# A change to a kernel

A Trainium2 kernel in raw Bass. Each change is traced through the code before it is run; then its result is given, and at the end why.

## The inputs

From the reference program:

~~~python
D_MODEL = 1024
BATCH = 1
SEQ = 1024
DEPTH = 1
MEM_LEN = 256
EXPAND = 2
D_MIX = EXPAND * D_MODEL
GLA_HEADS = 4
GLA_HEAD_K = 128
GLA_HEAD_V = 256
GLA_KEY_WIDTH = GLA_HEADS * GLA_HEAD_K
GLA_VAL_WIDTH = GLA_HEADS * GLA_HEAD_V
GLA_LOWRANK = 16
GLA_GATE_TAU = 16.0
HGRN_HEADS = 4
HGRN_HEAD_DIM = 128
HGRN_WIDTH = HGRN_HEADS * HGRN_HEAD_DIM
LB_FLOOR = 1e-30
XATTN_HEADS = 4
XATTN_HEAD_DIM = 128
XATTN_WIDTH = XATTN_HEADS * XATTN_HEAD_DIM
SPLIT_SIZES = (GLA_KEY_WIDTH, GLA_KEY_WIDTH, GLA_VAL_WIDTH, GLA_LOWRANK,
               HGRN_WIDTH, HGRN_WIDTH, HGRN_WIDTH,
               XATTN_WIDTH,
               D_MIX)
D_IN_PROJ = 6160
CHUNK = 16
NORM_EPS = 1e-6
PLE_DIM = 256
CHUNK_2 = 128
A_GROUPS = 8
A_GROUP_DIM = D_MODEL // A_GROUPS
A_WIDTH = A_GROUPS * A_GROUP_DIM
B_HEADS = 8
B_QK_DIM = 64
B_V_DIM = 2 * B_QK_DIM
B_QK_WIDTH = B_HEADS * 2 * B_QK_DIM
B_WIDTH = B_HEADS * B_V_DIM
Q_BLOCK = 128
ROPE_THETA = 10000.0
LN_EPS = 1e-5
RMS_EPS = 1e-5
def setup_inputs(seed=0):
    out = dict(first_inputs(seed))
    for name, value in second_inputs(seed + 1).items():
        if name != "x":
            out[name + "_2"] = value
    return out
def setup_inputs(seed=0):
    import zlib
    import numpy as np
    out = dict(_drawn_inputs(seed))
    spreads = {}
    factors = {'gla_b_gate': 3.449,
     'a_ln_g_2': 35.718,
     'a_ln_b_2': 64.0,
     'a_b_s_2': 8.0,
     'b_lam_q1_2': 3.693,
     'b_lam_k1_2': 8.0,
     'b_lam_q2_2': 64.0,
     'b_lam_k2_2': 64.0,
     'b_subln_g_2': 8.0}
    for name, (base, spread) in spreads.items():
        noise = np.random.default_rng([zlib.crc32(name.encode()), seed]).standard_normal(out[name].shape)
        drawn = base * np.exp(spread * noise) if base else spread * noise
        out[name] = __import__('jax').numpy.asarray(drawn.astype(out[name].dtype))
    for name, factor in factors.items():
        out[name] = (out[name] * factor).astype(out[name].dtype)
    return out
~~~

## The kernel

This version passes the check below. Parts that the changes do not touch are left out, as marked.

~~~python
from contextlib import ExitStack
import concourse.bass as bass
import concourse.mybir as mybir
import numpy as np
F32 = mybir.dt.float32
F32R = mybir.dt.float32r
I32 = mybir.dt.int32
ACT = mybir.ActivationFunctionType
ALU = mybir.AluOpType
AX = mybir.AxisListType
P = 128
TOK = 1024
D = 1024
KT = D // P
NT = TOK // P
HALF = 512
CB = 256
# ... lines 18 to 29 left out
LAM_INIT = 0.2
ALPHA = 2.0 ** 0.25
NEG = -1e30
# ... lines 33 to 38 stand in the diff
ROWS2 = GB + D
VA, QH, KH, VH, PG = 0, D, 2 * D, 3 * D, 4 * D
NORM, MEMN, GLAB, HLB, GLAN, HGN, XAN, SUBG, E1, E2, ROOT = 0, 8, 16, 20, 24, 26, 27, 28, 29, 30, 31
def build(nc, I, out):
# ... lines 43 to 48 left out
    mixT = dram("mixT", [2 * D, TOK])
    x2_dram = dram("x2_dram", [TOK, D])
    feat2 = dram("feat2", [ROWS2, TOK])
    tok2 = dram("tok2", [TOK, 5 * D])
    ybT = dram("ybT", [D, TOK])
    prodA = dram("prodA", [D, TOK])
    prodB = dram("prodB", [D, TOK])
    ctx = ExitStack()
    with ctx:
        def sb(name, shape, dt=F32, where=ctx):
            return where.enter_context(nc.sbuf_tensor(name, shape, dt))
        def sem(name):
            return ctx.enter_context(nc.semaphore(name))
        ident = sb("ident", [P, P])
# ... lines 63 to 68 left out
        small = sb("small", [P, 64])
# ... lines 70 to 110 left out
        with ExitStack() as own:
            X = sb("X", [P, NT, D], F32, own)
            fill = sb("fill", [P, 2, TOK], F32, own)
            bc = sb("bc", [P, 2, D], F32, own)
            xj = sb("xj", [P, D], F32, own)
            with ExitStack() as part:
                fterm = sb("fill_terms", [P, 4, TOK], F32, part)
# ... lines 118 to 120 left out
        with ExitStack() as own:
            sv = sb("sm_v", [P, D], F32, own)
            svn = sb("sm_vn", [P, D], F32, own)
            su = sb("sm_u", [P, 8, P], F32, own)
            sz = sb("sm_z", [P, 8, P], F32, own)
# ... lines 126 to 131 left out
        with ExitStack() as own:
# ... lines 133 to 142 left out
            dg = sb("da_gate", [P, TOK], F32, own)
            dy = sb("da_y", [P, TOK], F32, own)
            don = sb("da_on", [P, 2, P], F32, own)
# ... lines 146 to 152 left out
            dlam = sb("da_lam", [P, 8], F32, own)
        def bank(n, count=1):
# ... lines 155 to 158 left out
        ps_6, ps_7 = bank(6)[:, 0, :], bank(7)[:, 0, :]
        ps_fill = [ps_a[:, 0, :], ps_a[:, 1, :], ps_b[:, 0, :], ps_b[:, 1, :]]
        credits = {}
        def credited(name, engine, credit):
            s = sem(name)
# ... lines 164 to 168 left out
        w_loaded = [sem("w_loaded0"), sem("w_loaded1")]
        w_high = sem("w_high")
        w_split = credited("w_split", "pool", 2)
        tile_done = credited("tile_done", "pe", 8)
        tile_out = credited("tile_out", "act", 2)
        stored = [credited(f"stored{n}", "act", 16) for n in range(SLOTS)]
        phase = sem("phase")
        fill_in = [sem("fill_in0"), sem("fill_in1")]
        fill_tp = sem("fill_tp")
        fill_hi = sem("fill_hi")
        fill_lo = sem("fill_lo")
        step = sem("step")
# ... lines 181 to 193 left out
        class Segment:
            g, u = 0, 0
            def __init__(self, n, form, func, dest, at, scale=1.0):
                self.n, self.form, self.func, self.dest, self.at, self.scale = n, form, func, dest, at, scale
                self.place(Segment.g, Segment.u, 2, 0)
                Segment.g += n
                Segment.u += n if func is not None else 0
                self.u_end = Segment.u
            def place(self, g, u, stride, it0):
                self.first, self.stride = g, stride
                self.g0, self.u0, self.at0 = g - it0 * stride, u - it0 * stride, self.at - it0 * 2 * CB
        def alternate(segs, it0):
            g, u = segs[0].first, segs[0].u0
            for n, s in enumerate(segs):
                s.place(g + 2 * n, u + 2 * n, 2 * len(segs), it0)
            return segs
        Segment.g = Segment.u = 0
        gemm1 = [
            Segment(2, "F", ACT.Copy, feat1, Q1, P ** -0.5),
            Segment(2, "F", ACT.Copy, feat1, K1),
            Segment(4, "F", ACT.Copy, feat1, HQ),
            Segment(4, "T", ACT.Copy, tok1, 0),
            Segment(2, "T", ACT.Copy, tok1, D),
            Segment(2, "F", ACT.Copy, feat1, XQ),
            Segment(8, "F", ACT.Silu, feat1, GATE),
        ]
        gemm_out = [[Segment(4, "T", None, None, 0)] for h in range(2)]
        gemm2 = [
# ... lines 222 to 236 stand in the diff
                sp.wait_ge(w_split, pair * 2 + (b + 1))
# ... lines 238 to 251 stand in the diff
            act.wait_ge(tile_done, it * (4 * s.stride) + (4 * (s.g0 + b) + 12))
            act.wait_ge(w_loaded[b], it * (8 * s.stride) + (s.g0 // 2 + 2) * 16)
            nc.scalar.activation(w_hi[b][:], w_raw[:, b, :, :], ACT.Copy).then_inc(w_high, 1)
        PARTS = 4
        def gemm_part(pe, s, it, b, i, part):
            if part == 0:
                if i == 0:
                    pe.wait_ge(w_split, it * s.stride + (s.g0 + b + 3))
                pe.wait_ge(tile_out, it * (4 * s.stride) + (4 * (s.g0 + b) + i + 1))
            if s.form == "F":
                f, h = i // 2, i % 2
                for k in range(part * KT // PARTS, (part + 1) * KT // PARTS):
                    wh, wl = [x[b][:, k, f * P:(f + 1) * P] for x in (w_hi, w_lo)]
                    ah, al = [x[:, k, h * HALF:(h + 1) * HALF] for x in (at_hi, at_lo)]
                    nc.tensor.matmul(ps_gemm[i % 2], wh, ah, start=(k == 0), stop=False)
                    nc.tensor.matmul(ps_gemm[i % 2], wh, al, start=False, stop=False)
                    last = nc.tensor.matmul(ps_gemm[i % 2], wl, ah, start=False, stop=(k == KT - 1))
            else:
                for n in range(part * 2 * KT // PARTS, (part + 1) * 2 * KT // PARTS):
                    j, k = n // KT, n % KT
                    t = 2 * i + j
                    o = ps_gemm[i % 2][:, j * CB:(j + 1) * CB]
                    wh, wl = [x[b][:, k, :] for x in (w_hi, w_lo)]
                    ah, al = [x[:, k, t * P:(t + 1) * P] for x in (at_hi, at_lo)]
                    nc.tensor.matmul(o, ah, wh, start=(k == 0), stop=False)
                    nc.tensor.matmul(o, ah, wl, start=False, stop=False)
                    last = nc.tensor.matmul(o, al, wh, start=False, stop=(k == KT - 1))
            if part == PARTS - 1:
                last.then_inc(tile_done, 1)
# ... lines 281 to 287 left out
        def evacuate(act, s, it, b, i):
            t = 4 * (s.g0 + b) + i
            act.wait_ge(tile_done, it * (4 * s.stride) + (t + 9))
            act.wait_ge(stored[i], it * (16 * s.stride) + (s.u0 + b + 1) * 16)
            nc.scalar.activation(stage[:, i, :], ps_gemm[i % 2], s.func, scale=s.scale).then_inc(tile_out, 1)
            if s.form == "F":
                row = it * (2 * CB) + (s.at0 + b * CB + (i // 2) * P)
                to = s.dest[bass.ds(row, P), (i % 2) * HALF:(i % 2 + 1) * HALF]
                of = stage[:, i, :]
            else:
                col = it * (2 * CB) + (s.at0 + b * CB)
                to = s.dest[2 * i * P:2 * (i + 1) * P, bass.ds(col, CB)].rearrange("(t p) n -> p t n", p=P)
                of = stage[:, i, :].rearrange("p (t n) -> p t n", t=2)
            act.wait_ge(tile_out, it * (4 * s.stride) + (t + 3))
            act.dma_start(to, of).then_inc(stored[i], 16)
        def gemm_act(act, segs):
            for s in segs:
                with act.Fori(0, s.n // 2) as it:
                    for b in range(2):
                        if s.func is not None:
                            for i in range(4):
# ... lines 309 to 322 stand in the diff
                    for b in range(2):
                        for i in range(4):
                            dve.wait_ge(tile_done, it * 8 + (4 * (s.g0 + b) + i + 9))
                            x = X[:, 2 * i:2 * i + 2, bass.ds(it * (2 * CB) + (s.at0 + b * CB), CB)]
                            nc.vector.tensor_tensor(x, ps_gemm[i % 2].rearrange("p (t n) -> p t n", t=2), x,
                                                    ALU.add).then_inc(tile_out, 1)
        def all_stored(eng, segs):
            for n in range(SLOTS):
                eng.wait_ge(stored[n], 16 * (segs[-1].u_end + 1))
        def all_products(eng, segs):
            eng.wait_ge(tile_done, 4 * (segs[-1].first + segs[-1].n) + 8)
        consts_in, mem_ld, ss_done, rs_done = (sem(n) for n in ("consts_in", "mem_ld", "ss_done", "rs_done"))
        x_ld = [sem(f"x_ld{t}") for t in range(NT)]
        memw_ld = [sem("memw_ld0"), sem("memw_ld1")]
        scaled, mem_tp, mem_ev, mem_prod, mem_out = (
            sem(n) for n in ("scaled", "mem_tp", "mem_ev", "mem_prod", "mem_out"))
        def p0_sp(sp):
            sp.dma_start(mem_in[:], I["mem"].rearrange("(t p) d -> p t d", p=P)).then_inc(mem_ld, 16)
            for to, of in ((ident, "ident"), (cols, "cols"), (causal, "causal"), (w_up, "w_up")):
# ... lines 342 to 353 left out
        def p0_act(act):
            junk = stage[:].rearrange("p (a b) n -> p a (b n)", a=2)
            for t in range(MT + NT):
# ... lines 357 to 359 left out
                nc.scalar.activation(junk[:, t % 2], mem_in[:, t, :] if t < MT else x0[:, t - MT, :], ACT.Square,
                                     scale=D ** -0.5, accum_out=small[:, t:t + 1]).then_inc(ss_done, 1)
# ... lines 362 to 370 left out
            for b in range(2):
                act.wait_ge(w_loaded[b], 16)
                nc.scalar.activation(w_hi[b][:], w_raw[:, b, :, :], ACT.Copy).then_inc(w_high, 1)
# ... lines 374 to 437 left out
        gl_ld, gl_high, gl_low, gl_prod, gl_out = (sem(n) for n in ("gl_ld", "gl_high", "gl_low", "gl_prod", "gl_out"))
        z_prod, z_in, g_act, g_dve, g_st, k_st = (sem(n) for n in ("z_prod", "z_in", "g_act", "g_dve", "g_st", "k_st"))
        hf_ld = sem("hf_ld")
        lb_act, lb_dve = sem("lb_act"), sem("lb_dve")
# ... lines 442 to 467 left out
        def p1_act(act):
            act.wait_ge(gl_ld, 16)
            nc.scalar.activation(gl_hi[:], gl_raw[:], ACT.Copy).then_inc(gl_high, 1)
            for h in range(2):
                act.wait_ge(gl_prod, h + 1)
                nc.scalar.activation(glrT[:, h * HALF:(h + 1) * HALF], ps_b[0:16, h, :], ACT.Copy).then_inc(gl_out, 1)
# ... lines 474 to 510 left out
        def p1_dve(dve):
# ... lines 512 to 531 left out
            for h in range(HEADS):
# ... lines 533 to 550 left out
                nc.vector.tensor_copy(small[:, 0:1], small[:, 16:17]).then_inc(g_dve, 1)
        r_const, r_in, r_in_v, r_in_g = (sem(n) for n in ("r_const", "r_in", "r_in_v", "r_in_g"))
        r_b, r_D, r_E = (sem(n) for n in ("r_b", "r_D", "r_E"))
        r_Z = credited("r_Z", "pool", 16)
        r_sc = credited("r_sc", "pe", 1)
        r_kt = sem("r_kt")
        r_kTe = credited("r_kTe", "act", 1)
        r_kv = sem("r_kv")
# ... lines 559 to 562 left out
        r_ss, r_rs = sem("r_ss"), sem("r_rs")
# ... lines 564 to 622 left out
        def p2_dve(dve):
            dve.wait_ge(r_const, 32)
            for h0, nv, _ in groups():
                with dve.Fori(0, HEADS) as it:
                    for hf in range(2):
# ... lines 628 to 648 left out
                        for cc in range(CH):
                            c = 4 * hf + cc
                            h8 = 8 * h0 + c
                            if c < NT - 1:
# ... lines 653 to 656 left out
                                else:
                                    nc.vector.scalar_tensor_tensor(rS[:, 0:nv * P], rS[:, 0:nv * P], rdec[:, c:c + 1],
                                                                   ps_6[:, 0:nv * P], ALU.mult, ALU.add).then_inc(r_S, 1)
# ... lines 660 to 665 left out
                            for v in range(nv):
                                tok = slice(cc * P, (cc + 1) * P)
# ... lines 668 to 681 left out
        def p2_act(act):
            for h0, nv, scale in groups():
                with act.Fori(0, HEADS) as it:
                    for hf in range(2):
# ... lines 686 to 699 left out
                        for cc in range(CH):
# ... lines 701 to 703 left out
                            nc.scalar.activation(rjunk[:, 0:nv * P], ps_b[:, 1, 0:nv * P], ACT.Square,
                                                 scale=(nv * P) ** -0.5, accum_out=small[:, c:c + 1]).then_inc(r_ss, 1)
# ... lines 706 to 709 left out
                            nc.scalar.activation(ron[:, c % 2, 0:nv * P], ps_b[:, 1, 0:nv * P], ACT.Copy,
                                                 scale=small[:, 8 + c:9 + c]).then_inc(r_on, 1)
# ... lines 712 to 716 left out
        def rec_keys(act, it, h0, hf, cc):
            c = 4 * hf + cc
            if c < NT - 1:
                act.wait_ge(r_kt, it * 7 + (7 * h0 + c + 1))
                nc.scalar.activation(rkT[:, c % 2, :], ps_b[:, 0, (c % 2) * P:(c % 2 + 1) * P], ACT.Copy).then_inc(r_kTe, 1)
        def p2_pe(pe):
            for h0, nv, _ in groups():
                with pe.Fori(0, HEADS) as it:
                    for hf in range(2):
# ... lines 726 to 730 left out
                        for cc in range(CH):
                            c = 4 * hf + cc
                            h8 = 8 * h0 + c
                            tok = slice(cc * P, (cc + 1) * P)
# ... lines 735 to 755 left out
        def rec_products(pe, it, h0, hf, cc):
            c = 4 * hf + cc
            tok = slice(cc * P, (cc + 1) * P)
# ... lines 759 to 764 left out
            if c < NT - 1:
                if c == 0:
                    pe.wait_ge(r_kTe, it * 7 + (7 * h0 + 1))
                nc.tensor.transpose(ps_b[:, 0, (c % 2) * P:(c % 2 + 1) * P], rZ[:, 8, tok], ident[:]).then_inc(r_kt, 1)
        c_in, c_nm, c_r, c_t, c_te, c_o, c_ss, c_f, c_F = (
            sem(n) for n in ("c_in", "c_nm", "c_r", "c_t", "c_te", "c_o", "c_ss", "c_f", "c_F"))
        c_s, c_rs = sem("c_s"), sem("c_rs")
# ... lines 772 to 817 left out
        def p3_act(act):
            with act.Fori(0, HEADS) as it:
                for hf in range(2):
                    act.wait_ge(c_nm, it * 2 + (hf + 1))
                    for j in range(CH):
                        nc.scalar.activation(cp[:, j, :], ps_a[:, j // 2, (j % 2) * MEM:(j % 2 + 1) * MEM], ACT.Exp,
                                             bias=small[:, 4 + j:5 + j], scale=XSCALE,
                                             accum_out=small[:, 8 + j:9 + j]).then_inc(c_e, 1)
                    act.wait_ge(c_t, it * 2 + (hf + 1))
                    nc.scalar.activation(cpT[:].rearrange("p j m n -> p (j m n)"), ps_b[:].rearrange("p a n -> p (a n)"),
                                         ACT.Copy).then_inc(c_te, 1)
                    act.wait_ge(c_o, it * 2 + (hf + 1))
                    act.wait_ge(c_r, it * 2 + (hf + 1))
                    for j in range(CH):
                        nc.scalar.activation(cjunk[:, j, :], ps_6[:, j * P:(j + 1) * P], ACT.Square,
                                             scale=small[:, 16 + j:17 + j], accum_out=small[:, 20 + j:21 + j]).then_inc(c_ss, 1)
# ... lines 834 to 838 left out
        def p3_dve(dve):
            with dve.Fori(0, HEADS) as it:
                for hf in range(2):
# ... lines 842 to 846 left out
                    nc.vector.tensor_scalar(small[:, 4:8], small[:, 0:4], -XSCALE, None, ALU.mult).then_inc(c_nm, 1)
                    dve.wait_ge(c_e, it * 8 + (4 * hf + 8))
                    nc.vector.reciprocal(small[:, 12:16], small[:, 8:12]).then_inc(c_f, 1)
                    dve.wait_ge(c_f, it * 6 + (3 * hf + 2))
                    nc.vector.tensor_scalar(small[:, 16:20], small[:, 12:16], P ** -0.5, None, ALU.mult).then_inc(c_r, 1)
                    dve.wait_ge(c_rs, it * 4 + (2 * hf + 2))
                    nc.vector.tensor_tensor(small[:, 28:32], small[:, 24:28], small[:, 12:16], ALU.mult).then_inc(c_f, 1)
# ... lines 854 to 860 left out
                    tok = slice(hf * HALF, (hf + 1) * HALF)
                    nc.vector.scalar_tensor_tensor(cmx[:, tok], ps_7, cols[:, XAN:XAN + 1], cg[:, tok], ALU.mult,
                                                   ALU.mult).then_inc(c_mx, 1)
        x_in, bc_in, x2_st = sem("x_in"), sem("bc_in"), sem("x2_st")
        n_ss, n_rs, n_scaled, n_out, n_var, n_root = (sem(n) for n in ("n_ss", "n_rs", "n_scaled", "n_out", "n_var", "n_root"))
        FILLED0, FILLED1, FILLED2 = 2 * KT, 3 * KT, 4 * KT
        FILLED3 = 6 * KT
        def fill_load(sp, src, before, loads):
            for k in range(KT):
                if k >= 2:
                    sp.wait_ge(fill_lo, before + k - 1)
                sp.dma_start(fill[:, k % 2, :], src[k * P:(k + 1) * P, :]).then_inc(fill_in[k % 2], 16)
        def fill_high(act, loads):
            for k in range(KT):
                act.wait_ge(fill_in[k % 2], 16 * ((loads + k) // 2 + 1))
                nc.scalar.activation(at_hi[:, k, :], fill[:, k % 2, :], ACT.Copy).then_inc(fill_hi, 1)
# ... lines 877 to 893 left out
        def p4_act(act):
# ... lines 895 to 899 left out
            act.wait_ge(tile_out, 4 * (gemm_out[1][0].first + 4) + 2)
            for t in range(NT):
                if t:
                    act.wait_ge(n_ss, t)
                nc.scalar.activation(xj[:], X[:, t, :], ACT.Square, scale=D ** -0.5,
                                     accum_out=small[:, t:t + 1]).then_inc(n_ss, 1)
            for n in range(2 * KT):
                act.wait_ge(fill_tp, 2 * KT + n + 1)
                nc.scalar.activation(at_hi[:, n % KT, n // KT * HALF:(n // KT + 1) * HALF], ps_fill[n % 4],
                                     ACT.Copy).then_inc(fill_hi, 1)
        def p4_dve(dve):
# ... lines 911 to 917 left out
            for t in range(NT):
                dve.wait_ge(n_rs, 2 * t + 2)
                rs = small[:, 16 + t:17 + t]
                nc.vector.scalar_tensor_tensor(X[:, t, :], X[:, t, :], rs, bc[:, 0, :], ALU.mult,
                                               ALU.mult).then_inc(n_scaled, 1)
            for n in range(2 * KT):
                k, h = n % KT, n // KT
                dve.wait_ge(fill_hi, FILLED2 + n + 1)
                part = slice(h * HALF, (h + 1) * HALF)
                nc.vector.tensor_tensor(at_lo[:, k, part], ps_fill[n % 4], at_hi[:, k, part].bitcast(F32),
# ... lines 928 to 934 left out
        def p5_pe(pe):
            pe.wait_ge(fill_lo, FILLED3)
# ... lines 937 to 942 stand in the diff
        s_lo = credited("s_lo", "pool", 1)
        def p7_sp(sp):
# ... lines 945 to 949 left out
            with sp.Fori(0, NT) as it:
# ... lines 951 to 953 left out
                sp.dma_start(sv[:], tok2[bass.ds(row, P), VA:VA + D]).then_inc(s_in_v, 16)
                for to, at in ((su, UA), (sz, ZA)):
                    sp.dma_start(to[:], feat2[at:at + D, bass.ds(row, P)].rearrange("(g p) n -> p g n", p=P)).then_inc(s_in_u, 16)
        def p7_pool(pool):
            with pool.Fori(0, NT) as it:
                pool.wait_ge(s_st1, it * 4 + 2)
                root(pool, small[:, 2:3], small[:, 1:2], E2, s_rs, it * 2 + 1)
# ... lines 961 to 963 left out
        def p7_dve(dve):
            dve.wait_ge(s_const, 80)
            for g in range(8):
# ... lines 967 to 977 stand in the diff
                dve.wait_ge(s_rs, it * 2 + 2)
                nc.vector.tensor_scalar(sv[:], sv[:], small[:, 0:1], small[:, 2:3], ALU.subtract, ALU.mult).then_inc(s_st1, 1)
                dve.wait_ge(s_st1, it * 4 + 3)
                nc.vector.tensor_tensor(sv[:], sv[:], sgb[:, 0, :], ALU.mult).then_inc(s_st1, 1)
                dve.wait_ge(s_st1, it * 4 + 4)
                dve.wait_ge(s_p, it + 1)
                nc.vector.tensor_tensor(svn[:], sv[:], sgb[:, 1, :], ALU.add).then_inc(s_vn, 1)
# ... lines 985 to 987 left out
                                        ALU.add).then_inc(s_vn, 1)
                dve.wait_ge(s_vn, it * 2 + 2)
# ... lines 990 to 995 stand in the diff
            pe.wait_ge(s_ws, 1)
            with pe.Fori(0, NT) as it:
# ... lines 998 to 1004 left out
            gemm_pe(pe, gemm_a)
        d_const, d_in, d_in_v = sem("d_const"), sem("d_in"), sem("d_in_v")
        d_tab, d_taba = sem("d_tab"), sem("d_taba")
        d_rq = sem("d_rq")
        d_rk = sem("d_rk")
        d_tq, d_tk = sem("d_tq"), sem("d_tk")
# ... lines 1011 to 1013 left out
        d_x = sem("d_x")
        d_nm = sem("d_nm")
# ... lines 1016 to 1019 left out
        d_o = credited("d_o", "pe", 1)
        d_ss, d_rs = sem("d_ss"), sem("d_rs")
        d_on = credited("d_on", "dve", 1)
        d_F = credited("d_F", "pe", 2)
        d_y = credited("d_y", "dve", 1)
        d_st = credited("d_st", "act", 16)
        DSCALE = DK ** -0.5
        AT_GROUPS = sum((qb + 4) // 4 for qb in range(NT))
        def p8_sp(sp):
# ... lines 1029 to 1036 stand in the diff
                    for to, at in ((dq, QH), (dk, KH)):
# ... lines 1038 to 1045 stand in the diff
            for n, (a, b) in enumerate(((x1, c), (x2, s), (x2, c), (x1, s))):
                eng.tensor_tensor(tmp[:, n], a, b, ALU.mult).then_inc(done, 1)
            eng.wait_ge(done, it * 6 + 4)
            eng.tensor_tensor(x1, tmp[:, 0], tmp[:, 1], ALU.subtract).then_inc(done, 1)
# ... lines 1050 to 1066 stand in the diff
            turns = dang[:, 1]
            link(dve, nc.vector.tensor_tensor(dang[:, 0], dpos[:].rearrange("p (t o) -> p t o", o=1).broadcast_to([P, NT, 32]),
                                              dfr[:].broadcast_to([P, NT, 32]), ALU.mult))
# ... lines 1070 to 1080 left out
            nc.vector.memset(dlam[:, 6:8], 0.0).then_inc(d_tab, 1)
            link(dve, nc.vector.tensor_tensor(dlv[:, 0:4:2, :], dlv[:, 0:4:2, :], dlv[:, 1:4:2, :], ALU.mult))
            nc.vector.tensor_reduce(dlam[:, 0:2], dlv[:, 0:4:2, :], AX.X, ALU.add).then_inc(d_tab, 1)
            dve.wait_ge(d_taba, 3)
            link(dve, nc.vector.tensor_tensor(dlam[:, 4:5], dlam[:, 3:4], dlam[:, 2:3], ALU.subtract))
            link(dve, nc.vector.tensor_scalar(dlam[:, 5:6], dlam[:, 4:5], -LAM_INIT, None, ALU.add))
            link(dve, nc.vector.tensor_scalar(dlam[:, 6:7], cols[:, SUBG:SUBG + 1], 1.0 - LAM_INIT, None, ALU.mult))
            with dve.Fori(0, B_HEADS) as it:
# ... lines 1089 to 1093 left out
                for qb in range(NT):
                    n = (qb + 1) * P
                    dve.wait_ge(d_e, it * 16 + (2 * qb + 4))
                    nc.vector.reciprocal(small[:, 8:10], small[:, 4:6]).then_inc(d_x, 1)
                    dve.wait_ge(d_x, it * 56 + (7 * qb + 5))
                    nc.vector.tensor_tensor(small[:, 10:11], small[:, 9:10], dlam[:, 5:6], ALU.mult).then_inc(d_x, 1)
                    dve.wait_ge(d_x, it * 56 + (7 * qb + 6))
                    nc.vector.tensor_scalar(dp[:, 1, 0:n], dp[:, 1, 0:n], small[:, 10:11], None, ALU.mult).then_inc(d_x, 1)
                    dve.wait_ge(d_x, it * 56 + (7 * qb + 7))
# ... lines 1103 to 1120 stand in the diff
                x = it * 56 + (7 * qb + 2 * m)
                diag = flat[:, qb * P:(qb + 1) * P]
                dve.wait_ge(d_s, it * 16 + (2 * qb + m + 2))
                nc.vector.tensor_tensor(diag, diag, causal[:], ALU.add).then_inc(d_x, 1)
                dve.wait_ge(d_x, x + 1)
                nc.vector.reduce_max(small[:, m:m + 1], flat[:, 0:(qb + 1) * P], AX.X).then_inc(d_x, 1)
                dve.wait_ge(d_x, x + 2)
                nc.vector.tensor_scalar(small[:, 2 + m:3 + m], small[:, m:m + 1], -DSCALE, None, ALU.mult).then_inc(d_nm, 1)
        def p8_act(act):
            act.wait_ge(d_tab, 1)
            for n in range(2):
# ... lines 1132 to 1140 stand in the diff
                                  ).then_inc(d_in_v, 16)
                    act.wait_ge(d_y, it * 8 + 1)
# ... lines 1143 to 1153 stand in the diff
                            if j == 0:
                                act.wait_ge(d_o, it * 8 + (qb + 1))
                            nc.scalar.activation(daT[:, 4 * j:4 * j + w, :].rearrange("p a n -> p (a n)"), ps_6[:, 0:w * P],
                                                 ACT.Copy).then_inc(d_ate, 1)
# ... lines 1158 to 1169 stand in the diff
        def attention_exp(act, it, qb):
            act.wait_ge(d_a, it * 8 + (qb + 1))
            for m, ps in enumerate((ps_a, ps_b)):
                act.wait_ge(d_nm, it * 16 + (2 * qb + m + 1))
                n = (qb + 1) * P
                nc.scalar.activation(dp[:, m, 0:n], ps[:].rearrange("p a n -> p (a n)")[:, 0:n], ACT.Exp,
# ... lines 1176 to 1183 stand in the diff
                        for t in range(NT):
# ... lines 1185 to 1201 stand in the diff
                            for b in range(w):
                                kb = 4 * j + b
# ... lines 1204 to 1223 stand in the diff
                pe.wait_ge(d_e, it * 16 + (2 * qb + m + 1))
                rows = slice(m * DK, (m + 1) * DK)
                for a in range(0, n, HALF):
                    w = min(HALF, n - a)
                    last = nc.tensor.matmul(ps[:, a // HALF, 0:w], dqT[rows, qb * P:(qb + 1) * P], dkT[rows, a:a + w],
# ... lines 1229 to 1235 stand in the diff
            gemm_sp(sp, gemm_b)
            all_stored(sp, gemm_b)
            for k in range(KT):
                if k:
                    sp.wait_ge(m_sum, 2 * k)
                for n, of in enumerate((feat2[GA:GA + D, :], prodA, feat2[GB:GB + D, :], prodB)):
                    sp.dma_start(fterm[:, n, :], of[k * P:(k + 1) * P, :]).then_inc(m_in, 16)
            gemm_sp(sp, gemm_last)
            sp.wait_ge(m_sum, 2 * KT)
# ... lines 1245 to 1250 left out
            for t in range(NT):
                if t >= 2:
                    sp.wait_ge(p_out, t - 1)
                sp.dma_start(fill[:, t % 2, :], tok2[t * P:(t + 1) * P, PG:PG + D]).then_inc(pg_in, 16)
                sp.wait_ge(pg_in, 16 * (t + 1))
# ... lines 1256 to 1259 left out
        def p9_pe(pe):
            pe.wait_ge(fill_lo, FILLED3 + KT)
            gemm_pe(pe, gemm_b)
# ... lines 1263 to 1272 left out
            gemm_pe(pe, gemm_last)
        def p9_act(act):
            fill_high(act, 2 * KT)
# ... lines 1276 to 1288 stand in the diff
                dve.wait_ge(m_sum, 2 * k + 1)
                if k >= 2:
                    dve.wait_ge(fill_lo, FILLED3 + KT + k - 1)
                nc.vector.tensor_tensor(fill[:, k % 2, :], fterm[:, 0, :], fterm[:, 2, :], ALU.add).then_inc(m_sum, 1)
                dve.wait_ge(fill_hi, FILLED3 + KT + k + 1)
                nc.vector.tensor_tensor(at_lo[:, k, :], fill[:, k % 2, :], at_hi[:, k, :].bitcast(F32),
                                        ALU.subtract).then_inc(fill_lo, 1)
# ... lines 1296 to 1302 stand in the diff
                                               ALU.add).then_inc(p_out, 1)
# ... lines 1304 to 1310 stand in the diff
                    last = nc.vector.bn_stats(st[:, 6 * n:6 * n + 6], X[:, t, n * HALF:(n + 1) * HALF])
                link(dve, last)
                nc.vector.bn_aggr(small[:, 0:2], st).then_inc(n_var, 1)
                dve.wait_ge(n_root, 2 * t + 2)
                link(dve, nc.vector.tensor_scalar(X[:, t, :], X[:, t, :], small[:, 0:1], small[:, 2:3], ALU.subtract, ALU.mult))
# ... lines 1316 to 1319 left out
        def _(sp):
# ... lines 1321 to 1329 left out
            p4_sp(sp)
            phase_end(sp, 5)
            gemm_sp(sp, gemm2)
# ... lines 1333 to 1339 stand in the diff
            phase_end(sp, 8)
            p9_sp(sp)
        @block.gpsimd
        def _(pool):
# ... lines 1344 to 1353 left out
            for t in range(NT):
                pool.wait_ge(n_ss, t + 1)
                root(pool, small[:, 16 + t:17 + t], small[:, t:t + 1], E1, n_rs, 2 * t + 1)
# ... lines 1357 to 1440 left out
def kernel(**inputs):
# ... lines 1442 to 1448 left out
    weights = np.concatenate([blocks(w) for w in (
# ... lines 1450 to 1480 left out
    feed, I = {}, {}
# ... lines 1482 to 1484 left out
        I[name] = nc.dram_tensor(f"in_{name}", v.shape, mybir.dt.from_np(v.dtype), kind="ExternalInput").ap()
# ... lines 1486 to 1489 left out
~~~

## The check

Each version is built for the chip and then run in the instruction-level simulator with its race detector on. The run must end, and the outputs must be finite and agree with the reference within bounds. A version can fail by a data race, a semaphore race, a deadlock, NaN or inf, wrong values, a read of memory that it has not written, or a refusal by the build. The simulator fills memory that was never written with NaN and refuses most reads of bytes that still belong to an earlier tile.

## Change 1, to the kernel above

~~~diff
--- before.py
+++ after.py
@@ -33,6 +33,7 @@
 TWO_PI_HI = 6.28125
 TWO_PI_LO = 2 * np.pi - TWO_PI_HI
 ROUND = 1.5 * 2.0 ** 23
+TOTAL_BLOCKS = (6 + 2 + 9 + 1 + 3) * D // CB
 Q1, K1, HQ, HF, XQ, GATE = 0, 512, 1024, 1536, 2048, 2560
 ROWS1 = GATE + 2 * D
 UA, ZA, ZB, GA, GB = 0, 1024, 2048, 3072, 4096
@@ -222,15 +223,6 @@
             Segment(12, "T", ACT.Copy, tok2, QH),
             Segment(4, "F", ACT.Silu, feat2, ZB),
         ]
-        beside_attention = (
-            (0, 2, alternate([Segment(4, "T", ACT.Gelu, tok2, VA), Segment(4, "F", ACT.Gelu, feat2, UA)], 0)),
-            (2, 4, alternate([Segment(4, "F", ACT.Silu, feat2, ZA), Segment(4, "T", ACT.Sigmoid, tok2, PG)], 2)),
-            (4, 8, alternate([Segment(8, "F", ACT.Sigmoid, feat2, GA)], 4)),
-        )
-        gemm_a = [Segment(4, "F", ACT.Copy, prodA, 0)]
-        gemm_b = [Segment(4, "F", ACT.Copy, prodB, 0)]
-        gemm_last = [Segment(2, "T", None, None, c) for c in (0, 2 * CB)]
-        BLOCKS = Segment.g
         def load_pair(sp, pair):
             for b in range(2):
                 row = sp.snap(pair * (2 * P) + b * P)
@@ -238,14 +230,14 @@
                 sp.dma_start(w_raw[:, b, :, :].rearrange("p k n -> p (k n)"),
                              I["weights"][bass.ds(row, P), :]).then_inc(w_loaded[b], 16)
         def gemm_sp(sp, segs):
-            with sp.Fori(segs[0].first // 2 + 1, min((segs[-1].first + segs[-1].n) // 2 + 1, BLOCKS // 2)) as pair:
+            with sp.Fori(segs[0].first // 2 + 1, min((segs[-1].first + segs[-1].n) // 2 + 1, TOTAL_BLOCKS // 2)) as pair:
                 load_pair(sp, pair)
         def split_low(pool, it, b):
             pool.wait_ge(w_high, it * 2 + (b + 1))
             pool.tensor_tensor(w_lo[b][:], w_raw[:, b, :, :], w_hi[b][:].bitcast(F32),
                                ALU.subtract).then_inc(w_split, 1)
         def low_of(pool, segs):
-            with pool.Fori(segs[0].first // 2 + 1, min((segs[-1].first + segs[-1].n) // 2 + 1, BLOCKS // 2)) as it:
+            with pool.Fori(segs[0].first // 2 + 1, min((segs[-1].first + segs[-1].n) // 2 + 1, TOTAL_BLOCKS // 2)) as it:
                 for b in range(2):
                     split_low(pool, it, b)
         def split_high(act, s, it, b):
@@ -309,14 +301,40 @@
                                 evacuate(act, s, it, b, i)
                         if s is not gemm_last[-1]:
                             split_high(act, s, it, b)
-        def beside_part(pe, segs, it, n):
-            pair, b, i, part = n // (8 * PARTS), n // (4 * PARTS) % 2, n // PARTS % 4, n % PARTS
-            gemm_part(pe, segs[pair], it, b, i, part)
-        def beside_out(act, segs, it, n):
-            pair, b, i = n // 8, n // 4 % 2, n % 4
-            evacuate(act, segs[pair], it, b, i)
-            if i == 3:
-                split_high(act, segs[pair], it, b)
+        class Beside:
+            def __init__(self, h0, h1, segs, shares):
+                self.h0, self.h1, self.segs = h0, h1, alternate(segs, h0)
+                self.parts = len(segs) * 8 * PARTS
+                self.cuts = [round(self.parts * sum(shares[:n]) / sum(shares)) for n in range(len(shares) + 1)]
+            def products(self, pe, it, slot):
+                for n in range(self.cuts[slot], self.cuts[slot + 1]):
+                    pair, b, i, part = n // (8 * PARTS), n // (4 * PARTS) % 2, n // PARTS % 4, n % PARTS
+                    gemm_part(pe, self.segs[pair], it, b, i, part)
+            def tiles(self, slot):
+                return range(self.cuts[slot] // PARTS, self.cuts[slot + 1] // PARTS)
+            def results(self, act, it, slot):
+                for n in self.tiles(slot):
+                    s, b, i = self.segs[n // 8], n // 4 % 2, n % 4
+                    evacuate(act, s, it, b, i)
+                    if i == 3:
+                        split_high(act, s, it, b)
+            def lows(self, pool, it, slot):
+                for n in self.tiles(slot):
+                    if n % 4 == 3:
+                        split_low(pool, it * len(self.segs) + (self.segs[0].g0 // 2 + n // 8 + 1), n // 4 % 2)
+            def weights(self, sp, it):
+                for n in range(len(self.segs)):
+                    load_pair(sp, it * len(self.segs) + (self.segs[0].g0 // 2 + n + 1))
+        SLOT_SHARES = [4] + [2, 2] * NT
+        beside_attention = (
+            Beside(0, 2, [Segment(4, "T", ACT.Copy, tok2, VA), Segment(4, "F", ACT.Copy, feat2, UA)], SLOT_SHARES),
+            Beside(2, 4, [Segment(4, "F", ACT.Copy, feat2, ZA), Segment(4, "T", ACT.Copy, tok2, PG)], SLOT_SHARES),
+            Beside(4, 8, [Segment(8, "F", ACT.Copy, feat2, GA)], SLOT_SHARES),
+        )
+        gemm_a = [Segment(4, "F", ACT.Copy, prodA, 0)]
+        gemm_b = [Segment(4, "F", ACT.Copy, prodB, 0)]
+        gemm_last = [Segment(2, "T", None, None, c) for c in (0, 2 * CB)]
+        assert Segment.g == TOTAL_BLOCKS
         def gemm_dve_add(dve, segs):
             for s in segs:
                 with dve.Fori(0, s.n // 2) as it:
@@ -937,6 +955,7 @@
             gemm_pe(pe, gemm2)
         s_const, s_in_v, s_in_u = sem("s_const"), sem("s_in_v"), sem("s_in_u")
         s_ws, s_vn, s_st1, s_rs = sem("s_ws"), sem("s_vn"), sem("s_st1"), sem("s_rs")
+        s_f = sem("s_f")
         s_p = credited("s_p", "pe", 1)
         s_y = credited("s_y", "dve", 1)
         s_hi = credited("s_hi", "act", 1)
@@ -967,11 +986,11 @@
                 last = nc.vector.tensor_tensor(sws[:, g, :], sws[:, g, :], swm[:], ALU.mult)
             last.then_inc(s_ws, 1)
             with dve.Fori(0, NT) as it:
-                dve.wait_ge(s_in_v, it * 16 + 16)
+                dve.wait_ge(s_f, it * 3 + 1)
                 for n in range(2):
                     last = nc.vector.bn_stats(sst[:, n, :], sv[:, n * HALF:(n + 1) * HALF])
                 last.then_inc(s_st1, 1)
-                dve.wait_ge(s_in_u, it * 32 + 32)
+                dve.wait_ge(s_f, it * 3 + 3)
                 dve.wait_ge(s_st1, it * 4 + 1)
                 nc.vector.tensor_tensor(su[:], su[:], sz[:], ALU.mult)
                 nc.vector.bn_aggr(small[:, 0:2], sst[:].rearrange("p a n -> p (a n)")).then_inc(s_st1, 1)
@@ -990,6 +1009,11 @@
                 nc.vector.tensor_tensor(sya[:], sya[:], su[:], ALU.mult).then_inc(s_y, 1)
         def p7_act(act):
             with act.Fori(0, NT) as it:
+                act.wait_ge(s_in_v, it * 16 + 16)
+                nc.scalar.activation(sv[:], sv[:], ACT.Gelu).then_inc(s_f, 1)
+                act.wait_ge(s_in_u, it * 32 + 32)
+                nc.scalar.activation(su[:], su[:], ACT.Gelu).then_inc(s_f, 1)
+                nc.scalar.activation(sz[:], sz[:], ACT.Silu).then_inc(s_f, 1)
                 act.wait_ge(s_y, it + 2)
                 nc.scalar.activation(at_hi[:, :, bass.ds(it * P, P)], sya[:], ACT.Copy).then_inc(s_hi, 1)
         def p7_pe(pe):
@@ -1029,8 +1053,8 @@
             for to, of in ((dposi[:], I["positions"]), (dfr[:, 0, :], I["freq"].partition_broadcast(P)),
                            (dlv[:].rearrange("p a n -> p (a n)"), I["lam"].partition_broadcast(P))):
                 sp.dma_start(to, of).then_inc(d_const, 16)
-            for h0, h1, segs in beside_attention:
-                with sp.Fori(h0, h1) as it:
+            for gemm in beside_attention:
+                with sp.Fori(gemm.h0, gemm.h1) as it:
                     row = sp.snap(it * P)
                     sp.wait_ge(d_ek, it + 1)
                     sp.wait_ge(d_eq, it + 1)
@@ -1038,8 +1062,7 @@
                         sp.dma_start(to[:].rearrange("p t m a n -> p t (m a n)"),
                                      tok2[:, at:at + D].rearrange("(t p) n -> p t n", p=P)[:, :, bass.ds(row, P)]
                                      ).then_inc(d_in, 16)
-                    for n in range(len(segs)):
-                        load_pair(sp, it * len(segs) + (segs[0].g0 // 2 + n + 1))
+                    gemm.weights(sp, it)
         def rope(eng, x, tmp, done, it):
             x1, x2 = x[:, :, :, 0, :], x[:, :, :, 1, :]
             c, s = [dcs[:, n].broadcast_to([P, NT, 2, 32]) for n in range(2)]
@@ -1050,17 +1073,16 @@
             eng.tensor_tensor(x2, tmp[:, 2], tmp[:, 3], ALU.add).then_inc(done, 1)
         def p8_pool(pool):
             pool.wait_ge(d_taba, 3)
-            for h0, h1, segs in beside_attention:
-                every = NT // (2 * len(segs))
-                with pool.Fori(h0, h1) as it:
+            for gemm in beside_attention:
+                with pool.Fori(gemm.h0, gemm.h1) as it:
                     pool.wait_ge(d_in, it * 32 + 32)
                     rope(pool, dk, dtk, d_rk, it)
+                    gemm.lows(pool, it, 0)
                     for qb in range(NT):
                         pool.wait_ge(d_ss, it * 8 + (qb + 1))
                         root(pool, small[:, 13:14], small[:, 12:13], E2, d_rs, it * 16 + (2 * qb + 1))
-                        if qb % every == every - 1:
-                            n = qb // every
-                            split_low(pool, it * len(segs) + (segs[0].g0 // 2 + n // 2 + 1), n % 2)
+                        gemm.lows(pool, it, 1 + 2 * qb)
+                        gemm.lows(pool, it, 2 + 2 * qb)
         def p8_dve(dve):
             dve.wait_ge(d_const, 48)
             link(dve, nc.vector.tensor_copy(dpos[:], dposi[:]))
@@ -1103,18 +1125,26 @@
                     dve.wait_ge(d_at, it * AT_GROUPS + (sum((q + 4) // 4 for q in range(qb)) + 1))
                     nc.vector.scalar_tensor_tensor(da[:, 0:n], dp[:, 0, 0:n], small[:, 8:9], dp[:, 1, 0:n], ALU.mult,
                                                    ALU.add).then_inc(d_a, 1)
+                    if qb:
+                        outputs_norm(dve, it, qb - 1)
                     if qb < NT - 1:
                         scores_max(dve, it, qb + 1)
-                    dve.wait_ge(d_rs, it * 16 + (2 * qb + 2))
-                    dve.wait_ge(d_F, it * 8 + (qb + 1))
-                    nc.vector.tensor_scalar(don[:, qb % 2, :], ps_7[:, 0:P], small[:, 13:14], None, ALU.mult).then_inc(d_on, 1)
-                    if qb == 0:
+                    if qb == 1:
                         dve.wait_ge(d_in_v, it * 32 + 32)
                         dve.wait_ge(d_st, it * 16 + 16)
-                    dve.wait_ge(d_F, it * 8 + (qb + 3))
-                    tok = slice(qb * P, (qb + 1) * P)
-                    nc.vector.scalar_tensor_tensor(dy[:, tok], ps_7[:, P:2 * P], dlam[:, 6:7], dg[:, tok], ALU.mult,
-                                                   ALU.mult).then_inc(d_y, 1)
+                    if qb:
+                        outputs_gate(dve, it, qb - 1)
+                outputs_norm(dve, it, NT - 1)
+                outputs_gate(dve, it, NT - 1)
+        def outputs_norm(dve, it, qb):
+            dve.wait_ge(d_rs, it * 16 + (2 * qb + 2))
+            dve.wait_ge(d_F, it * 8 + (qb + 1))
+            nc.vector.tensor_scalar(don[:, qb % 2, :], ps_7[:, 0:P], small[:, 13:14], None, ALU.mult).then_inc(d_on, 1)
+        def outputs_gate(dve, it, qb):
+            dve.wait_ge(d_F, it * 8 + (qb + 3))
+            tok = slice(qb * P, (qb + 1) * P)
+            nc.vector.scalar_tensor_tensor(dy[:, tok], ps_6[:, 0:P], dlam[:, 6:7], dg[:, tok], ALU.mult,
+                                           ALU.mult).then_inc(d_y, 1)
         def scores_max(dve, it, qb):
             for m, ps in enumerate((ps_a, ps_b)):
                 flat = ps[:].rearrange("p a n -> p (a n)")
@@ -1132,9 +1162,8 @@
                 nc.scalar.activation(dcs[:, n], dcs[:, n], ACT.Sin).then_inc(d_taba, 1)
             act.wait_ge(d_tab, 2)
             nc.scalar.activation(dlam[:, 2:4], dlam[:, 0:2], ACT.Exp).then_inc(d_taba, 1)
-            for h0, h1, segs in beside_attention:
-                with act.Fori(h0, h1) as it:
-                    per = len(segs)
+            for gemm in beside_attention:
+                with act.Fori(gemm.h0, gemm.h1) as it:
                     row = act.snap(it * P)
                     act.wait_ge(d_o, it * 8 + 1)
                     act.dma_start(dv[:], tok2[:, VH:VH + D].rearrange("(t p) n -> p t n", p=P)[:, :, bass.ds(row, P)]
@@ -1143,11 +1172,11 @@
                     act.dma_start(dg[:], feat2[ZB:ZB + D, :][bass.ds(row, P), :]).then_inc(d_in_v, 16)
                     act.wait_ge(d_tq, it + 1)
                     nc.scalar.activation(dqT[:], ps_a[:].rearrange("p a n -> p (a n)"), ACT.Copy).then_inc(d_eq, 1)
+                    gemm.results(act, it, 0)
+                    attention_exp(act, it, 0)
                     g = 0
                     for qb in range(NT):
-                        n = (qb + 1) * P
-                        if qb == 0:
-                            attention_exp(act, it, qb)
+                        gemm.results(act, it, 1 + 2 * qb)
                         for j in range((qb + 4) // 4):
                             w = min(4, qb + 1 - 4 * j)
                             act.wait_ge(d_at, it * AT_GROUPS + (g + 2))
@@ -1158,12 +1187,10 @@
                             g += 1
                         if qb < NT - 1:
                             attention_exp(act, it, qb + 1)
-                        for n in range(per - 1):
-                            beside_out(act, segs, it, per * qb + n)
+                        gemm.results(act, it, 2 + 2 * qb)
                         act.wait_ge(d_o, it * 8 + (qb + 2))
                         nc.scalar.activation(djunk[:], ps_7[:, 0:P], ACT.Square, scale=P ** -0.5,
                                              accum_out=small[:, 12:13]).then_inc(d_ss, 1)
-                        beside_out(act, segs, it, per * qb + per - 1)
                     act.wait_ge(d_y, it * 8 + 9)
                     act.dma_start(ybT[bass.ds(it * P, P), :], dy[:]).then_inc(d_st, 16)
             act.wait_ge(d_st, 16 * (B_HEADS + 1))
@@ -1176,8 +1203,8 @@
                                      bias=small[:, 2 + m:3 + m], scale=DSCALE,
                                      accum_out=small[:, 4 + m:5 + m]).then_inc(d_e, 1)
         def p8_pe(pe):
-            for h0, h1, segs in beside_attention:
-                with pe.Fori(h0, h1) as it:
+            for gemm in beside_attention:
+                with pe.Fori(gemm.h0, gemm.h1) as it:
                     pe.wait_ge(d_e, it * 16 + 2)
                     for x, ps, done, ready in ((dq, ps_a, d_tq, d_rq), (dk, ps_b, d_tk, d_rk)):
                         pe.wait_ge(ready, it * 6 + 6)
@@ -1185,17 +1212,17 @@
                             last = nc.tensor.transpose(ps[:, t // 4, (t % 4) * P:(t % 4 + 1) * P],
                                                        x[:, t].rearrange("p m a n -> p (m a n)"), ident[:])
                         last.then_inc(done, 1)
+                    gemm.products(pe, it, 0)
                     pe.wait_ge(d_eq, it + 2)
                     pe.wait_ge(d_ek, it + 2)
                     attention_scores(pe, it, 0)
-                    per = len(segs) * PARTS
                     g = 0
                     for qb in range(NT):
                         if qb < NT - 1:
                             attention_scores(pe, it, qb + 1)
-                        for n in range(per // 2):
-                            beside_part(pe, segs, it, qb * per + n)
+                        gemm.products(pe, it, 1 + 2 * qb)
                         pe.wait_ge(d_a, it * 8 + (qb + 2))
+                        pe.wait_ge(d_y, it * 8 + max(qb, 1))
                         for j in range((qb + 4) // 4):
                             w = min(4, qb + 1 - 4 * j)
                             pe.wait_ge(d_ate, it * AT_GROUPS + (g + 1))
@@ -1204,20 +1231,21 @@
                                 last = nc.tensor.transpose(ps_6[:, b * P:(b + 1) * P], da[:, kb * P:(kb + 1) * P], ident[:])
                             last.then_inc(d_at, 1)
                             g += 1
-                        for n in range(per // 2, per * 3 // 4):
-                            beside_part(pe, segs, it, qb * per + n)
+                        gemm.products(pe, it, 2 + 2 * qb)
                         pe.wait_ge(d_ate, it * AT_GROUPS + (g + 1))
+                        if qb:
+                            outputs_transpose(pe, it, qb - 1)
                         if qb == 0:
                             pe.wait_ge(d_in_v, it * 32 + 32)
                         pe.wait_ge(d_on, it * 8 + (qb + 1))
-                        pe.wait_ge(d_y, it * 8 + (qb + 1))
                         for kb in range(qb + 1):
                             last = nc.tensor.matmul(ps_7[:, 0:P], daT[:, kb, :], dv[:, kb, :], start=(kb == 0), stop=(kb == qb))
                         last.then_inc(d_o, 1)
-                        for n in range(per * 3 // 4, per):
-                            beside_part(pe, segs, it, qb * per + n)
-                        pe.wait_ge(d_on, it * 8 + (qb + 2))
-                        nc.tensor.transpose(ps_7[:, P:2 * P], don[:, qb % 2, :], ident[:]).then_inc(d_F, 1)
+                    outputs_transpose(pe, it, NT - 1)
+        def outputs_transpose(pe, it, qb):
+            pe.wait_ge(d_on, it * 8 + (qb + 2))
+            pe.wait_ge(d_y, it * 8 + (qb + 1))
+            nc.tensor.transpose(ps_6[:, 0:P], don[:, qb % 2, :], ident[:]).then_inc(d_F, 1)
         def attention_scores(pe, it, qb):
             n = (qb + 1) * P
             for m, ps in enumerate((ps_a, ps_b)):
@@ -1229,7 +1257,7 @@
                                             start=True, stop=True)
                 last.then_inc(d_s, 1)
         m_in = sem("m_in")
-        m_sum = sem("m_sum")
+        m_sum, m_gate, pg_gate = sem("m_sum"), sem("m_gate"), sem("pg_gate")
         p_in, p_prod, p_out, pg_in, o_st, f_ld = (sem(n) for n in ("p_in", "p_prod", "p_out", "pg_in", "o_st", "f_ld"))
         def p9_sp(sp):
             fill_load(sp, ybT, FILLED3, 2 * KT)
@@ -1276,13 +1304,20 @@
             gemm_act(act, gemm_b)
             all_products(act, gemm_b)
             for k in range(KT):
+                act.wait_ge(m_in, 64 * (k + 1))
+                for n in (0, 2):
+                    nc.scalar.activation(fterm[:, n, :], fterm[:, n, :], ACT.Sigmoid).then_inc(m_gate, 1)
                 act.wait_ge(m_sum, 2 * k + 2)
                 nc.scalar.activation(at_hi[:, k, :], fill[:, k % 2, :], ACT.Copy).then_inc(fill_hi, 1)
+            for t in range(NT):
+                act.wait_ge(pg_in, 16 * (t + 1))
+                nc.scalar.activation(fill[:, t % 2, :], fill[:, t % 2, :], ACT.Sigmoid).then_inc(pg_gate, 1)
             gemm_act(act, gemm_last)
         def p9_dve(dve):
             fill_low(dve, FILLED3)
             all_products(dve, gemm_b)
             for k in range(KT):
+                dve.wait_ge(m_gate, 2 * k + 2)
                 dve.wait_ge(m_in, 64 * (k + 1))
                 link(dve, nc.vector.tensor_tensor(fterm[:, 0, :], fterm[:, 0, :], fterm[:, 1, :], ALU.mult))
                 nc.vector.tensor_tensor(fterm[:, 2, :], fterm[:, 2, :], fterm[:, 3, :], ALU.mult).then_inc(m_sum, 1)
@@ -1296,7 +1331,7 @@
             dve.wait_ge(x_in, 32)
             for t in range(NT):
                 dve.wait_ge(p_prod, t + 1)
-                dve.wait_ge(pg_in, 16 * (t + 1))
+                dve.wait_ge(pg_gate, t + 1)
                 link(dve, nc.vector.tensor_tensor(fill[:, t % 2, :], ps_a[:].rearrange("p a n -> p (a n)"),
                                                   fill[:, t % 2, :], ALU.mult))
                 nc.vector.scalar_tensor_tensor(X[:, t, :], X[:, t, :], ALPHA, fill[:, t % 2, :], ALU.mult,
@@ -1304,7 +1339,7 @@
             dve.wait_ge(p_out, NT)
             gemm_dve_add(dve, gemm_last)
             dve.wait_ge(bc_in, 48)
-            dve.wait_ge(tile_out, 4 * BLOCKS + 2)
+            dve.wait_ge(tile_out, 4 * TOTAL_BLOCKS + 2)
             for t in range(NT):
                 st = small[:, 16:28]
                 for n in range(2):
@@ -1333,7 +1368,7 @@
             all_stored(sp, gemm2)
             phase_end(sp, 6)
             p8_sp(sp)
-            all_stored(sp, beside_attention[-1][2])
+            all_stored(sp, beside_attention[-1].segs)
             phase_end(sp, 7)
             p7_sp(sp)
             gemm_sp(sp, gemm_a)
~~~

### Trace

1. The diff, hunk by hunk.
 - `TOTAL_BLOCKS = 21*D//CB = 84`; `BLOCKS` goes, and `gemm_sp`, `low_of` and the final `tile_out` wait use the constant.
 - Class `Beside` replaces `beside_part`/`beside_out`: `products`, `results`, `lows`, `weights` over 17 slots. The segments' functions become Copy.
 - p7: ScalarE applies Gelu/Silu to `sv`, `su`, `sz`; new semaphore `s_f`.
 - p8 sp/pool: `weights`, `lows`.
 - p8 dve: `outputs_norm`/`outputs_gate` delayed by one block; the gate reads `ps_6[:, 0:P]`.
 - p8 act: results by slot; `attention_exp(0)` moved before the loop.
 - p8 pe: new slots, a `d_y` wait before the `ps_6` transposes, `outputs_transpose` into `ps_6`.
 - p9: Sigmoid on `fterm` 0 and 2 (`m_gate`) and on `fill` (`pg_gate`).
 - Block 8's `all_stored` uses `.segs`.

2. Is the block count right? Weight columns before: gemm1 has 2+2+4+4+2+2+8=24, gemm_out 4 each for 8, so 32. gemm2 shows 12+4 with lines possibly before; beside is 8+8+8=24, gemm_a and gemm_b 8, gemm_last 4. 32+16+24+8+4=84, which equals TOTAL_BLOCKS. The creation order of the segments is unchanged, and `gemm_last` in `gemm_act` resolves at call time. Closed by the assert.

3. Cuts. Shares total 4+32=36. Two segments: parts 64; cuts = round(64*(4+2k)/36): 7, 11, 14, 18, 21, 25, 28, 32, 36, 39, 43, 46, 50, 53, 57, 60, 64. The third entry has one segment, parts 32: 4 (3.56), 5, 7, 9, 11, 12, 14, 16, 18, 20, 21, 23, 25, 27, 28, 30, 32. `tiles(slot)` gives tiles whose last part ends in that slot: the range is floor(cut/4), and tile n is complete when cut>=4(n+1). Slot 0 with cut 7 gives tile 0. All tiles are covered, 16 and 8.

4. Gemm deadlock: PE part 0 of tile t waits `tile_out` for t-2 in engine order (credit 2). Two-segment case: PE slot 0 runs tile 0 and parts 0..2 of tile 1. ACT slot 0 evacuates tile 0. Slot 1 (cut 11) finishes tile 1 and has 3 parts of tile 2, which needs tile 0 out. Tile 2 is started in slot 1; ACT has evacuated tile 0 in slot 0, but before that ACT needs only `d_tq`. Fine. At a later slot PE starting tile n needs tile n-2 evacuated, which finished in an earlier or the same slot. With at most 4 parts per slot, tile n-2 finishes at least 4 parts before tile n starts, so normally an earlier slot. Slot 0 with 7 parts holds tile 0 and starts 1, needing the previous iteration's second-last tile, ready from its final slots.

5. Is w_split met? Tile i==0 of block (pair, b) waits for the low split of that block, which is two blocks after the one whose results trigger `split_high`. Block B+2 high is split after block B's last tile; low by Pool at the same slot. First entry: block 1 starts at tile 4; blocks 0 and 1 were split earlier. Block 2 starts at part 32, slot 8 (cut[8]=32). Block 0's tile 3 finishes at part 16, slot 3 (14..18). Pool does `lows(1+2qb)` for slot 3 at qb=1 after waiting `d_ss` for qb=1. PE in slot 8 is qb=3 second slot. Pool's `lows` of slot 3 needs `d_ss` of qb 1, ready by PE's `d_o` of qb 1. Closes.
 One-segment case: block 1 starts at part 16, slot 8 (cut 16); the previous iteration's block 1 finished in slot 16, whose low is run by Pool at qb=7. Next iteration block 0 starts at slot 0 and needs the split by the previous block 0, tile 3, part 16, in slot 7. Block 1 (start slot 8) needs the previous iteration's slot 16 split: Pool reaches it after qb=7 `root`, and ACT does results of slot 16 before its Square. Good.
 Pool in iteration it+1 waits `d_in`, then `rope` before slot 0; slot 0 never ends a block, so nothing hangs there.
 `w_high` in `split_low`: the argument times 2 plus b+1. For g0/2+n//8+1 with two segments and pair 0: old code passed the same expression with n//2. Same value.

6. Weight loads: `load_pair` on SP waits `w_split` pair*2+b+1. SP in iteration it issues d_in loads, then weights for pairs which wait for splits; next iteration's dq/dk loads follow. Pair p+1's load waits for pair p's low, given at Pool; ACT `split_high` for p+1 in this iteration needs the load. For two segments: weights n=0 waits the split of the pair already in place; `split_high` of block 0 at slot 3. Second pair load waits `w_split` for the first split, done at slot 3/7. Same as old order.

7. ps_6 in attention. PE qb: transposes of `da` into ps_6 after waiting `d_y` it*8+max(qb,1). d_y is credited 1, so count 1+completed. At qb=0 the wait is it*8+1: all earlier heads' gates done. At qb=1: it*8+1 means no gate of this head yet, none has been transposed. qb=2: 1+1 gate, gate 0. Gate qb-2 had its transpose during PE qb-1. Correct. DVE gate(qb-2) runs in DVE block qb-1, after `scores_max(qb)`. That needs scores(qb), which PE issues in block qb-1, before. Fine.
 `outputs_transpose(qb-1)` in PE block qb: after `d_ate` g+1 (g advanced), so ACT has read every ps_6 group; d_on it*8+qb+1 (credit 1) is norm(qb-1); d_y it*8+qb is gate(qb-2). DVE norm(qb-1) runs in DVE block qb after `d_a`; needs d_rs for qb-1 and d_F it*8+(qb-1)+1 = credit 2 means it*8+qb-2 transposes done: don slot reuse by transpose qb-3. OK.
 PE next block: da transpose waits the gate via d_y; gate(qb-1) in DVE block qb, d_F it*8+qb+2 → qb transposes, that is transpose(qb-1). Good.

8. ps_7: the matmul qb waits `d_on` it*8+(qb+1), i.e. norm(qb-1) has read ps_7. ACT's Square of qb-1 also reads ps_7; norm depended on d_rs, hence on d_ss. norm reads while ACT Square? ordered through Pool. Good. small[:,12:13]/13: Square(qb) overwrites small 12 after d_o qb, after norm(qb-1). Pool writes 13 after d_ss(qb), after norm(qb-1). Good.

9. Deadlock cycle across ACT: ACT block qb: results(1+2qb), ate copies, exp(qb+1), results(2+2qb), Square(qb). exp(qb+1) waits d_a it*8+qb+2 and d_nm of qb+1. DVE: a(qb), norm(qb-1), scores_max(qb+1). norm(qb-1) needs Square(qb-1), ACT block qb-1, done. scores_max needs scores(qb+1), issued by PE first, waiting d_e of qb: exp(qb), ACT block qb-1. PE products slot 1+2qb comes before the da transposes, matching ACT. PE slot 2+2qb needs evacuations in earlier slots. PE then waits d_ate, norm(qb-1): fine. DVE gate(qb-1) needs transpose(qb-1), issued by PE in block qb after slot 2+2qb. DVE in block qb+1 waits nothing before. At qb==1 DVE waits d_in_v, d_st: ok.
 ACT start: `gemm.results(0)` then exp(0) needing d_nm, needing scores(0), which PE issues after products(0) and d_eq. d_ek comes from whoever copies dkT, in lines 1089 to 1093 on DVE presumably. Good. exp(0) waits d_a it*8+1: earlier.

10. The old code's `d_at` wait on DVE: da rewrite of qb waits d_at sum+1; transposes of previous qb, unchanged. daT reuse: ACT j==0 waits d_o it*8+qb+1: matmul qb-1 done. PE issues matmul qb-1 in block qb-1. Fine. ACT's `d_at` wait of g+2 unchanged.
 dv/dg reloads at next head: ACT d_o it*8+1 for dv; dg waits d_y it*8+1. End of the head: ACT waits d_y it*8+9, all eight gates. Good. Deadlock at the tail: ACT waits d_y of gate 7, needing PE `outputs_transpose(7)`, needing norm(7). Fine. PE next head waits d_e it*16+2.
 At DVE qb=1 the wait for dg precedes gate(0), its first reader.

11. ps_6 at the head's start: dq/dk transposes use ps_a, ps_b only. Gemm banks ps_gemm are others.

12. p7. Act: Gelu on sv after s_in_v; DVE waits s_f it*3+1. Does the next load of sv overwrite safely? SP's waits (951 to 953) are left out; they formerly guarded DVE's readers, which still come later than ACT's ops. s_f: ACT increments in FIFO order, one engine; su's is 2, sz's 3. DVE waits 3 for both. Deadlock: ACT for it does Gelu, then waits s_y it+2 (credit 1: sya it done). SP load of it+1 may precede. Fine.
 In-place on su [P,8,P] whole tile is legal. DVE's `su*sz` is followed by `sya*su` as before.
 Is every DVE reader of sv ordered after the Gelu? bn_stats behind s_f 1; yes. Race-detector view: DMA to sv then ACT write with wait; the next DMA on SP waits a DVE event that transitively follows ACT.

13. Activation values: Gelu/Silu/Sigmoid were used by the gemm evacuations, so values are the same after a DRAM round trip. `s.func` Copy with scale 1.0 float: legal as gemm1 does. Consumers of the altered arrays: tok2 VA, feat2 UA/ZA in p7; PG and GA in p9. ZB is still Silu in gemm2. GB: `feat2[GB:...]` is GA+1024; Segment(8, GA) covers 2048 rows, thus both GA and GB are raw, and Sigmoid on fterm 0 and 2 covers both.

14. p9 m_gate: ACT waits m_in 64(k+1), increments 2 per k; DVE waits 2k+2. SP refills fterm after m_sum 2k, DVE's add of k-1, which follows its reads. ACT k: Sigmoid(k), then waits m_sum 2k+2. Sigmoid(k+1) waits its load. No cycle.

15. pg_gate: ACT runs Sigmoid on fill[:, t%2] after pg_in 16(t+1). SP issues load t, then waits pg_in, and t>=2 waits p_out t-1. Writers of fill before: DVE sum, at_hi read; SP waits m_sum 2*KT, then at lines 1245 to 1250. Load 0 lands on fill[:,0], read by DVE's fill_lo at k=6 and ACT at k=6. SP's guard before it sits in the left-out lines and is not altered. But SP's order: `gemm_sp(sp, gemm_last)` precedes the pg loads in p9_sp. gemm_last's load_pair waits on w_split, for pairs up to min(84//2+..., 42). gemm_last first=80: Fori(41, 42), one pair 41. load_pair(41) waits w_split 82+b+1 = 83, 84; credit 2, so 81, 82 real splits: blocks 80, 81's lows. Their split_high is by ACT in gemm_b, and low_of by Pool. It therefore does not need gemm_last's act. Block 80/81 high: ACT split after tiles of blocks 78, 79, in gemm_b. Closes: no dependence on ACT being past the pg loop.
 PE: p9_pe then needs p_prod products (ple) before gemm_last; DVE p_out before gemm_dve_add. ACT's pg loop waits pg_in t, for which SP needs p_out t-1, needing pg_gate and p_prod. p_prod by PE lines 1263 to 1272 waits on things such as p_in, p_out, fill_lo; fill_lo needs ACT's fill_hi, issued before the loop. Then ACT goes on to gemm_last's splits. Closes as printed.

16. Block order: phase 8 `all_stored(sp, beside_attention[-1].segs)` uses segs[-1].u_end, kept by `place`. stored waits in `evacuate` unchanged. `gemm_part` it strides: place(it0=h0) as alternate did.

17. Last search: PE, `pe.wait_ge(d_in_v, ...)` still precedes the dv matmul. p7 follows p8 with sv aliasing attention buffers under phase(7). ACT in p7 now starts with `act.wait_ge(s_in_v)`; that load is by SP after phase 7, so ACT's write follows all stores; DVE and others' reads of aliased bytes from p8 must precede SP's load through phase_end. Same guard as SP's DMA itself.

18. small[:,12] vs exp's small 4/5: exp(qb+1) overwrites small[:,4:6] after d_a qb, reads done. scores_max(qb+1) writes small 0..3 after exp(qb). Norm reads 13 only. Reciprocal small 8:10 of qb follows a(qb-1). Fine.

19. Forecast: no fault found. The riskiest access is the DVE gate's read of `ps_6[:, 0:P]` amid the `da` transposes, closed by `pe.wait_ge(d_y, it * 8 + max(qb, 1))` and the `d_ate` wait before `outputs_transpose`. Remaining doubt lies in left-out guards of `fill`, `sv`, and `su`.

Verdict before the run: it passes the check (chance of passing: 77 in 100).

### Result

The version passed the check.

## Why change 1 passed

A near version failed with a data race:

~~~text
PsumBankConflict: PSUM bank conflict (core 0): DVE READ(bank7) and the earlier PE WRITE(bank7) both use PSUM bank 7, partitions 0-31, and nothing orders them: the earlier instruction is PE instruction #8681 and engine DVE is only synchronized with PE instructions through #8679.
Prior Instruction I-11484 :  PE Matmult out=[dt.float32@bank7_set:[[512, 128], [1, 128]]] in=[dt.float32@da_v_set+128:[[1024, 128], [1, 128]], dt.float32@da_aT_set+128:[[1024, 128], [1, 128]]] start_tensor_calc=False stop_tensor_calc=True tile_size=(128, 128) tile_position=(0, 0)  update:S[d_o]++1
[cut]
~~~

From that version to this one:

~~~diff
--- before.py
+++ after.py
@@ -1144,5 +1144,5 @@
             dve.wait_ge(d_F, it * 8 + (qb + 3))
             tok = slice(qb * P, (qb + 1) * P)
-            nc.vector.scalar_tensor_tensor(dy[:, tok], ps_7[:, P:2 * P], dlam[:, 6:7], dg[:, tok], ALU.mult,
+            nc.vector.scalar_tensor_tensor(dy[:, tok], ps_6[:, 0:P], dlam[:, 6:7], dg[:, tok], ALU.mult,
                                            ALU.mult).then_inc(d_y, 1)
         def scores_max(dve, it, qb):
@@ -1223,4 +1223,5 @@
                         gemm.products(pe, it, 1 + 2 * qb)
                         pe.wait_ge(d_a, it * 8 + (qb + 2))
+                        pe.wait_ge(d_y, it * 8 + max(qb, 1))
                         for j in range((qb + 4) // 4):
                             w = min(4, qb + 1 - 4 * j)
@@ -1232,7 +1233,7 @@
                             g += 1
                         gemm.products(pe, it, 2 + 2 * qb)
+                        pe.wait_ge(d_ate, it * AT_GROUPS + (g + 1))
                         if qb:
                             outputs_transpose(pe, it, qb - 1)
-                        pe.wait_ge(d_ate, it * AT_GROUPS + (g + 1))
                         if qb == 0:
                             pe.wait_ge(d_in_v, it * 32 + 32)
@@ -1245,5 +1246,5 @@
             pe.wait_ge(d_on, it * 8 + (qb + 2))
             pe.wait_ge(d_y, it * 8 + (qb + 1))
-            nc.tensor.transpose(ps_7[:, P:2 * P], don[:, qb % 2, :], ident[:]).then_inc(d_F, 1)
+            nc.tensor.transpose(ps_6[:, 0:P], don[:, qb % 2, :], ident[:]).then_inc(d_F, 1)
         def attention_scores(pe, it, qb):
             n = (qb + 1) * P
~~~

The easiest place to break is the delayed gate: DVE's `outputs_gate(qb - 1)` now runs while PE is already issuing the next `daT`/`dv` matmul. In PE's block qb that matmul, into `ps_7[:, 0:P]`, waits for `d_on` at `it * 8 + (qb + 1)`. With credit 1 this proves norm(qb-1) finished, but says nothing of gate(qb-1).

In the near version the gate read `ps_7[:, P:2 * P]`: other columns, same bank. The message names a DVE read of bank 7 after PE #8681, with DVE synchronized only through #8679. The matmul's operands at offset 128 with stop set mean kb=1 of qb=1. The reader is likely gate(0), and #8679 likely `outputs_transpose(0)`, counted by `d_F`. The message and the PSUM page of the Trainium skill give the same rule: two engines on one bank and quadrant need ordering, whatever the columns.

Here the transpose writes and the gate reads `ps_6[:, 0:P]`, so the matmul touches a different bank. The next writers of bank 6 wait: the `da` transposes through `pe.wait_ge(d_y, it * 8 + max(qb, 1))`, and `outputs_transpose` through its own `d_y` wait. ACT's copies out of `ps_6` are closed by the `d_ate` wait, now placed before `outputs_transpose`; without that order they would likely collide (not run).

On a chip. No chip run of this version is shown, and a pass in the simulator leaves that open.

The trace in hindsight. The forecast was right, and step 7 decided it: it counted `d_y`, `d_F`, `d_on` and `d_ate` around the gate's move to bank 6. Step 8 covered the bank 7 readers that remain.

Step 4, "ACT needs only d_tq": ACT also waits for `d_o` and `d_y` there, and `evacuate` waits for `tile_done` and `stored`. Step 4, "starts 1, needing the previous iteration's second-last tile": tile 0 needs that one; tile 1 needs the last tile, which ACT evacuates in slot 16. Step 9, "DVE in block qb+1 waits nothing before": that block opens with waits on `d_e`, `d_x` and `d_at`.

Step 9's source of `d_ek` was a guess; the `d_ate` credit and the guards of `fill`, `sv` and `su` rested on left-out lines. The pass settles those doubts for the simulator only.

To carry over. When a PSUM reader is delayed past the next product, list every write to its whole bank, and every read of it by another engine, that can now be issued before it, and check that each is either covered by a wait of that reader or held back by a semaphore counted after that reader, not after an earlier one.
